# Two-layer block: joint attention, gated MLP, bidirectional recurrence, modulated output projection

A Trainium2 kernel in Tile, and a series of changes to it. Each change is traced through the code, then its result is given.

For each layer `z_phase` projects the input with fp16 high and low weight pairs and leaves queries, gated MLP outputs and recurrence planes in DRAM tiles such as `QSd`, `YAd` and `LRd`. `att_phase` walks `steps`, one for each (block, head) unit and pair of key tiles: `maxp` finds the row maxima, `scores` takes the exponential, and `attend` accumulates in PSUM `LAG = 3` steps later. Side generators are pumped between these at fixed rates: `lru_back` runs the backward recurrence and stores `YCd`, `wo_prep` loads the output weights, `ada_pe` computes the next layer's modulation, and `wo` with `affine` finishes a block. Each tag has a fixed number of slots, and a read waits only for writes that stand earlier in the code. In `att_phase`, `tc.manual_schedule` keeps the tensor, vector, scalar and gpsimd engines in code order.

## The inputs

The reference program's inputs, by name, type and shape:

~~~text
x: float32 [1, 2048, 1024]
c: float32 [1, 1024]
ctx: float32 [1, 256, 1024]
c_ctx: float32 [1024]
w_ada: float32 [2, 1024, 3072]
b_ada: float32 [2, 3072]
w_in: float32 [2, 1024, 2560]
a_norm_g: float32 [2, 256]
a_norm_b: float32 [2, 256]
a_ws: float32 [2, 4, 128, 128]
a_bs: float32 [2, 4, 128]
q_norm_g: float32 [2, 64]
k_norm_g: float32 [2, 64]
conv_w: float32 [2, 4, 256]
conv_b: float32 [2, 256]
lru_wr: float32 [2, 2, 4, 64, 64]
lru_br: float32 [2, 2, 256]
lru_wi: float32 [2, 2, 4, 64, 64]
lru_bi: float32 [2, 2, 256]
lru_lam: float32 [2, 2, 256]
w_o: float32 [2, 1024, 1024]
ln_g: float32 [2, 1024]
ln_b: float32 [2, 1024]
~~~

## The kernel

This version passes the check below. Parts that the changes do not touch are left out, as marked.

~~~python
import math
from contextlib import ExitStack
from types import SimpleNamespace
import concourse.bass as bass
import concourse.tile as tile
from concourse import mybir
from concourse._compat import with_exitstack
F32 = mybir.dt.float32
F16 = mybir.dt.float16
BF16 = mybir.dt.bfloat16
I32 = mybir.dt.int32
AF = mybir.ActivationFunctionType
OP = mybir.AluOpType
AX = mybir.AxisListType.X
PSUM = bass.MemoryType.PSUM
DRAM = bass.MemoryType.DRAM
D = 1024
KC = 8
SEQ = 2048
CTX = 256
TB = 256
NB = 1 + SEQ // TB
NKT = (CTX + SEQ) // 128
D_IN = 2560
ALPHA = (2.0 * 2) ** 0.25
LN_EPS = 1e-6
RMS_EPS = 1e-6
WS = 256.0
def rows_bcast(src, n, parts=128):
    return bass.AP(tensor=src.tensor, offset=src.offset, ap=[[0, parts], [1, n]])
class Router:
    def __init__(self, open_pool, groups):
        self.by = {}
        for i, tags in enumerate(groups):
            pool = open_pool(i)
            for t in tags.split():
                self.by[t] = pool
    def tile(self, shape, dtype, name, tag=None, bufs=None):
        kw = {} if bufs is None else {"bufs": bufs}
        return self.by[tag or name].tile(shape, dtype, name=name, tag=tag or name, **kw)
# ... lines 41 to 46 left out
):
    nc = tc.nc
    DEPTH = w_in.shape[0]
    V, S, G, T = nc.vector, nc.scalar, nc.gpsimd, nc.tensor
    cst = ctx.enter_context(tc.tile_pool(name="cst", bufs=1))
    dr = ctx.enter_context(tc.tile_pool(name="dr", bufs=1, space=DRAM))
    idF = cst.tile([128, 128], F32, name="idF")
    idH = cst.tile([128, 128], F16, name="idH")
    nhalf = cst.tile([128, 32], F32, name="nhalf")
    vcs = cst.tile([128, KC, 2], F32, name="vcs")
    adaT = [[cst.tile([128, KC, 2], F32, name=f"adaT{l}{j}") for j in range(2)] for l in range(DEPTH)]
    gate_d = [dr.tile([2, D], F32, name=f"gate_d{l}") for l in range(DEPTH)]
    x1_d = dr.tile([SEQ, D], F32, name="x1_d")
    c1_d = dr.tile([CTX, D], F32, name="c1_d")
    KK = cst.tile([128, 2, NKT, 128], F16, name="KK")
    KB = cst.tile([65, 2, NKT, 128], F16, name="KB")
    VX = cst.tile([128, NKT, 2, 130], F16, name="VX")
    MZ = [cst.tile([128, 2, 65], F16, name=f"MZ{i}") for i in range(3)]
    def rsq(pool, dst, src, scale, eps, n):
        t = pool.tile([128, n], F32, name="rsq_t", tag=f"rsq{n}", bufs=2)
        G.tensor_scalar(t, src, scale, eps, op0=OP.mult, op1=OP.add)
        G.tensor_tensor(dst, t, nhalf[:, :n], op=OP.pow)
    def consts_late():
        V.memset(nhalf, -0.5)
        V.tensor_copy(idH, idF)
        V.memset(VX[:, :, :, 128:129], 1.0)
        for m in MZ:
            V.memset(m, 0.0)
        G.memset(KB[64:65], 1.0)
    def ada_start():
        with tc.tile_pool(name="c0", bufs=1) as p, tc.tile_pool(name="c0p", bufs=1, space=PSUM) as pp:
            craw = p.tile([16, 128], F32, name="craw")
# ... lines 79 to 81 left out
            for j in range(2):
                for k in range(KC):
                    w = p.tile([128, 2, 512], F32, name=f"wada{j}{k}")
# ... lines 85 to 88 left out
            for j in range(2):
                bt = p.tile([2, D], F32, name=f"bt{j}")
                nc.scalar.dma_start(bt, rows_bcast(b_ada[0, j * D:(j + 1) * D], D, 2))
                bts.append(bt)
            iot = p.tile([128, 128], I32, name="iot")
# ... lines 94 to 96 left out
            cps = pp.tile([128, 2, KC], F32, name="cps")
            T.transpose(cps.rearrange("p i k -> p (i k)"), craw, idF[:16, :16])
            V.tensor_copy(vcs, cps.rearrange("p i k -> p k i"))
            for j in range(2):
                acc = pp.tile([2, 2, 512], F32, name=f"acc{j}")
# ... lines 102 to 104 left out
                row = p.tile([2, D], F32, name=f"row{j}")
                V.scalar_tensor_tensor(row, acc.rearrange("p a b -> p (a b)"), float(j), bts[j],
                                       op0=OP.add, op1=OP.add)
                tp = pp.tile([128, KC, 2], F32, name=f"tp{j}")
# ... lines 109 to 111 left out
    GRP = {"uv": (0, 512), "ag": (512, 512), "kv": (1024, 512), "bg": (1536, 512), "cc": (2048, 512)}
    def load_w(l, g, pool, stage):
        c0, w = GRP[g]
        wh = pool.tile([128, KC, w], F16, name=f"wh_{g}")
        wl = pool.tile([128, KC, w], F16, name=f"wl_{g}")
# ... lines 117 to 126 left out
    def open_ahead(l):
        def op(i):
            return wst.enter_context(tc.tile_pool(name=f"pre{l}_{i}", bufs=1, side="right", reuse_waits="tile"))
        pre[l] = Router(op, ["wh_cc wl_cc", "xhp xlp",
                             "gqk gsw ang anb lwh lwl wsh wsl pc sp t0 t1 t2 t3"][:3])
    def setup(l, stile, ptile, q):
# ... lines 133 to 140 left out
        gqk = K.gqk = pool.tile([128, 2, 64], F32, "gqk")
        q.dma_start(gqk[:, 0], rows_bcast(q_norm_g[l], 64))
        q.dma_start(gqk[:, 1], rows_bcast(k_norm_g[l], 64))
        K.ang = pool.tile([128, 256], F32, "ang")
        q.dma_start(K.ang, rows_bcast(a_norm_g[l], 256))
        K.anb = pool.tile([128, 256], F32, "anb")
# ... lines 147 to 153 left out
        pc = K.pc = pool.tile([128, 26], F32, "pc")
# ... lines 155 to 158 left out
        gsw = K.gsw = pool.tile([128, 2, 2, 2, 16], F32, "gsw")
# ... lines 160 to 163 left out
        sp = K.sp = pool.tile([128, 4], F32, "sp")
        t0, t1, t2, t3 = (pool.tile([128, 4], F32, f"t{i}") for i in range(4))
# ... lines 166 to 186 left out
        wsh = K.wsh = pool.tile([128, 4, 128], F16, "wsh")
        V.tensor_copy(wsh.rearrange("p g q -> p (g q)"), wsp)
        wsl = K.wsl = pool.tile([128, 4, 128], F16, "wsl")
        V.tensor_tensor(wsl.rearrange("p g q -> p (g q)"), wsp, wsh.rearrange("p g q -> p (g q)"),
                        op=OP.subtract)
        lwh = K.lwh = pool.tile([128, 2, 2, 2, 128], F16, "lwh")
        lwl = K.lwl = pool.tile([128, 2, 2, 2, 128], F16, "lwl")
# ... lines 194 to 206 left out
    def pump(gens, n):
        while n and gens:
            try:
                next(gens[0])
                n -= 1
            except StopIteration:
                gens.pop(0)
    def layer(l):
# ... lines 215 to 218 left out
        QSd = [dr.tile([128, 8, TB], F16, name=f"QSd{l}_{b}") for b in range(NB)]
        SBd = [dr.tile([128, 2, 512], F32, name=f"SBd{l}_{b}") for b in range(NB)]
        YAd = [dr.tile([128, 2, 2, TB], F16, name=f"YAd{l}_{b}") for b in range(NB)]
        YCd = [dr.tile([128, 2, 2, TB], F16, name=f"YCd{l}_{b}") for b in range(NB)]
        LRd = [dr.tile([4, 128, 2, TB], F32, name=f"LRd{l}_{b}") for b in range(NB)]
        full = lambda b: b > 0 or not last
        ysc = lambda b: 2.0 ** -4 if b else 2.0 ** -8
        lp = lctx.enter_context(tc.tile_pool(name=f"lp{l}", bufs=1))
        hbl = [None, None]
        hbc = lp.tile([128, 2], F32, name="hbc")
        def z_phase():
            st = ExitStack()
            def op(i):
                return st.enter_context(tc.tile_pool(name=f"z{l}_{i}", bufs=1, reuse_waits="tile"))
            def pop(i):
                return st.enter_context(tc.tile_pool(name=f"zps{l}_{i}", bufs=1, space=PSUM, reuse_waits="tile"))
# ... lines 235 to 238 left out
            K = SET[l]
# ... lines 240 to 242 left out
            def stage():
                t = stg[cnt[0] % len(stg)]
                cnt[0] += 1
                return zp.tile([128, 512], F32, name="wf", tag=t, bufs=dep.get(t, 1))
            order = ["cc", "ag", "kv", "uv", "bg"]
            def ada_gate():
                for h in range(2):
                    ps = pp.tile([2, 512], F32, name="gtp", tag="zps", bufs=4)
                    c0 = 2 * D + h * 512
                    for k in range(KC):
                        w = zp.tile([128, 512], F32, name="wga", tag="xm", bufs=2)
# ... lines 254 to 256 left out
                    bt = zp.tile([2, 512], F32, name="gbt", tag="sbg")
# ... lines 258 to 260 left out
            W = Wt[l]
            rxb = [None] * NB
            hfl = [None, None]
            def lru(b):
                n = TB
                rx = rxb[b]
                xr = zp.tile([128, 2, n], F32, name="xr", tag="xr")
# ... lines 268 to 274 left out
                xrh = zp.tile([128, 2, n], F16, name="xrh", tag="xrh")
                V.tensor_copy(xrh, xr)
                xrl = zp.tile([128, 2, n], F16, name="xrl", tag="xrl")
# ... lines 278 to 280 left out
                for d in range(2):
                    gt = []
                    for gi in range(2):
                        ps = pp.tile([128, 2, n], F32, name="gps", tag="zc", bufs=2)
                        g = zp.tile([128, 2, n], F32, name=f"gt{gi}", tag=f"gt{gi}", bufs=1 + gi)
# ... lines 286 to 299 left out
                    th = zp.tile([128, 2, n], F32, name="th", tag="th")
                    S.activation(th, r, AF.Tanh)
                    a = zp.tile([128, 2, n], F32, name="lra", tag="lra", bufs=2)
# ... lines 303 to 309 left out
                    if d == 0:
                        h = r
                        hc = zp.tile([128, 2], F32, name="hc", tag="hc", bufs=2)
# ... lines 313 to 332 left out
            IW = 1.0 / WS
            xT = {}
            side, sets, late = [], [], []
            def start(g):
                if next(g, 0) is None:
                    side.append(g)
            def tick():
                for g in list(side):
                    if next(g, 0) == 0:
                        side.remove(g)
            def prep(b):
                ci = 0 if b else 1
                src = x_src[(b - 1) * TB:b * TB] if b else c_src
                xh = zp.tile([128, KC, n], F16, name="xh", tag="xh", bufs=2)
                xl = zp.tile([128, KC, n], F16, name="xl", tag="xl", bufs=2)
                xn = {}
                def xload(h):
                    for t in range(2):
                        xt = zp.tile([128, 512], F32, name="xn", tag="xn", bufs=3)
                        nc.sync.dma_start(xt, src[t * 128:(t + 1) * 128, h * 512:(h + 1) * 512])
                        xn[t, h] = xt
# ... lines 354 to 356 left out
                for k2 in range(KC // 2):
# ... lines 358 to 360 left out
                    tr = pp.tile([128, 2, n], F32, name="tr", tag="tr", bufs=2)
                    xm = zp.tile([128, 2, n], F32, name="xm", tag="xm", bufs=2)
# ... lines 363 to 374 left out
            def nat(xT_b, t, g, c0=0):
                xh, xl = xT_b
                wh, wl = W[g]
                w = 512 - c0
                ps = pp.tile([128, 512], F32, name="zps", tag="zps", bufs=4)
                ts = slice(t * 128, (t + 1) * 128)
                for k in range(KC):
                    T.matmul(ps[:, :w], xh[:, k, ts], wh[:, k, c0:], start=(k == 0), stop=False)
                    T.matmul(ps[:, :w], xh[:, k, ts], wl[:, k, c0:], start=False, stop=False)
                    T.matmul(ps[:, :w], xl[:, k, ts], wh[:, k, c0:], start=False, stop=(k == KC - 1))
                return ps
            def gmlp(b, uv, sag):
                mv = zp.tile([128, 2, 2], F32, name="mv", tag="mv")
                for t in range(2):
                    s6 = zp.tile([128, 6], F32, name="s6", tag="s6", bufs=2)
                    V.bn_stats(s6, uv[:, t, 256:512])
                    V.bn_aggr(mv[:, t], s6)
                rv = zp.tile([128, 2], F32, name="rv", tag="rv")
# ... lines 393 to 399 left out
                vhl = zp.tile([128, 2, 2, 256], F16, name="vhl", tag="vhl")
# ... lines 401 to 406 left out
                ga = pp.tile([128, 4, 2, 64], F32, name="ga", tag="zps", bufs=4)
# ... lines 408 to 418 left out
                yt = pp.tile([128, 2, n], F32, name="yt", tag="tr", bufs=2)
# ... lines 420 to 422 left out
                ya = zp.tile([128, 2, 2, n], F16, name="ya", tag="vhl")
# ... lines 424 to 426 left out
            def heads(b, qk, ss):
                h0 = 0 if full(b) else 8
                nh = 10 - h0
                rs = zp.tile([128, 2, 10], F32, name="rs", tag="rs")
                rt = zp.tile([128, 2, 10], F32, name="rt", tag="rt")
# ... lines 432 to 434 left out
                if full(b):
                    QS = zp.tile([128, 8, n], F16, name="QS", tag="QS")
                kcs, qcs = [], []
                for t in range(2):
# ... lines 439 to 441 left out
                    t1 = zp.tile([128, 10, 64], F32, name="t1", tag="t1")
# ... lines 443 to 446 left out
                    else:
                        rp = zp.tile([128, 2, 64], F32, name="rp", tag="rp")
                        r0 = (b - 1) * TB + t * 128
                        nc.sync.dma_start(rp, rope[r0:r0 + 128])
                        ct = zp.tile([128, 2, 64], F32, name="ct", tag="ct")
                        G.tensor_tensor(ct, rp[:, 0:1].to_broadcast([128, 2, 64]), K.gqk, op=OP.mult)
                        sn = zp.tile([128, 2, 64], F32, name="sn", tag="sn")
                        G.tensor_tensor(sn, rp[:, 1:2].to_broadcast([128, 2, 64]),
                                        K.gsw.rearrange("p a h s f -> p a (h s f)"), op=OP.mult)
                        t2 = zp.tile([128, 10, 64], F32, name="t2", tag="t2")
# ... lines 457 to 467 left out
                    kc = zp.tile([128, 2, 3, 64], F16, name="kc", tag="kc", bufs=2)
# ... lines 469 to 471 left out
                    if full(b):
                        qc = zp.tile([128, 8, 2, 64], F16, name="qc", tag="qc", bufs=2)
# ... lines 474 to 478 left out
                for t in range(2):
# ... lines 480 to 483 left out
                    kp = pp.tile([128, 2, 2, 128], F16, name="kp", tag="tr", bufs=2)
# ... lines 485 to 489 left out
                    if full(b):
                        qp = pp.tile([128, 8, 128], F16, name="qp", tag="tr", bufs=2)
# ... lines 492 to 496 left out
            def block(b, bi):
# ... lines 498 to 500 left out
                rx = zp.tile([128, 2, n + 3], F32, name="rx", tag="rx", bufs=2)
                rxb[b] = rx
                sg = zp.tile([128, 2, n], F32, name="sg", tag="sbg")
                wh, wl = W["cc"]
                for cc in range(4 if full(b) else 2):
                    ps = pp.tile([128, n], F32, name="cps", tag="zc", bufs=2)
# ... lines 507 to 532 left out
                qk = [zp.tile([128, 10, 64], F32, name=f"qk{t}", tag="qk", bufs=2) for t in range(2)]
                ss = zp.tile([128, 2, 10], F32, name="ss", tag="ss")
                if full(b):
                    sag = zp.tile([128, 2, 256], F32, name="sag", tag="sag", bufs=2)
# ... lines 537 to 544 left out
                for t in range(2):
# ... lines 546 to 554 left out
                    sq = zp.tile([128, 10, 64], F32, name="sq", tag="t1")
# ... lines 556 to 559 left out
                if full(b):
                    uv = zp.tile([128, 2, 512], F32, name="uv", tag="uv")
# ... lines 562 to 567 left out
                    for t in range(2):
                        sbg = zp.tile([128, 512], F32, name="sbg", tag="sbg")
# ... lines 570 to 574 left out
            with tc.manual_schedule(engines={nc.tensor.engine}):
# ... lines 576 to 579 left out
                if l == 0:
                    pump([load_w(l, "cc", pre[l], stage)], 100)
                    sets.append(setup(l, lambda sh, dt, nm: zp.tile(sh, dt, nm, tag="xm", bufs=2),
                                      lambda sh, dt, nm: pp.tile(sh, dt, nm, tag="tr", bufs=2), nc.scalar))
# ... lines 584 to 600 left out
        def att_phase():
            st = ExitStack()
            def op(i):
                return st.enter_context(tc.tile_pool(name=f"a{l}_{i}", bufs=1, reuse_waits="tile"))
            def pop(i):
                return st.enter_context(tc.tile_pool(name=f"aps{l}_{i}", bufs=1, space=PSUM, reuse_waits="tile"))
            p = Router(op, ["aQS aQB", "P Pl", "asb wad brow pxn pxm pm ol rc", "yB yt aya ayc", "OH OL",
                            "gB lng lnb r xw st6 amv arv anm rsq1"])
            pp = Router(pop, ["stp", "pv", "sps", "mm"])
            OH = p.tile([128, KC, D], F16, name="OH")
            OL = p.tile([128, KC, D], F16, name="OL")
            gB = p.tile([128, 2, D], F32, name="gB")
            lng = p.tile([128, D], F32, name="lng")
            lnb = p.tile([128, D], F32, name="lnb")
            PE, DV, PO = range(3)
            vt = [0.0, 0.0, 0.0]
            def use(e, cost):
                vt[e] = max(vt[e], vt[PE]) + cost
            def less_busy(cv, cg):
                v = max(vt[DV], vt[PE]) + cv <= max(vt[PO], vt[PE]) + cg
                use(DV if v else PO, cv if v else cg)
                return V if v else G
            def lru_back(p):
                items = [(b, cc) for b in ([0] if full(0) else []) + list(range(NB - 1, 0, -1)) for cc in range(2)]
                lrs = {}
                def ld(b, cc):
                    lr = lrs[b, cc] = p.tile([128, 4, TB], F32, name="lr", tag="lr", bufs=2)
                    na = 4 if b else 3
                    nc.sync.dma_start(lr[:, 0:na], LRd[b][0:na, :, cc].rearrange("a p t -> p a t"))
                ld(*items[0])
                for i, (b, cc) in enumerate(items):
                    if i + 1 < len(items):
                        ld(*items[i + 1])
                    yield
                    lr = lrs.pop((b, cc))
                    if b == 0:
                        hb = lr[:, 2]
                    else:
                        hb = p.tile([128, TB], F32, name="hb", tag=f"hb{cc}", bufs=2)
                        V.tensor_tensor_scan(hb[:, ::-1], lr[:, 2, ::-1], lr[:, 3, ::-1], hbl[cc],
                                             op0=OP.mult, op1=OP.add)
                        hbl[cc] = hb[:, 0:1]
                        use(DV, 0.35)
                    yield
                    G.tensor_tensor(lr[:, 0], lr[:, 0], hb, op=OP.add)
                    G.tensor_tensor(lr[:, 0], lr[:, 0], lr[:, 1], op=OP.mult)
                    use(PO, 1.4)
                    yield
                    yc = p.tile([128, 2, TB], F16, name="yc", tag="yc", bufs=2)
                    S.activation(yc[:, 0], lr[:, 0], AF.Copy, scale=ysc(b))
                    yield
                    V.scalar_tensor_tensor(yc[:, 1], lr[:, 0], ysc(b), yc[:, 0], op0=OP.mult, op1=OP.subtract)
                    use(DV, 0.33)
                    nc.sync.dma_start(YCd[b][:, :, cc], yc)
            def wo_prep():
                wfs = {}
                def ld(k):
                    wfs[k] = p.tile([128, D], F32, name="wof", tag="xw", bufs=2)
                    nc.sync.dma_start(wfs[k], w_o[l, k * 128:(k + 1) * 128])
                ld(0)
                ld(1)
                nc.sync.dma_start(gB[:, 0], rows_bcast(gate_d[l][0], D))
                if full(0):
                    nc.sync.dma_start(gB[:, 1], rows_bcast(gate_d[l][1], D))
                nc.sync.dma_start(lng, rows_bcast(ln_g[l], D))
                nc.sync.dma_start(lnb, rows_bcast(ln_b[l], D))
                for _ in range(3):
                    yield
                for k in range(KC):
                    S.activation(OH[:, k], wfs[k], AF.Copy, scale=WS)
                    yield
                    for q in range(2):
                        qs = slice(q * 512, (q + 1) * 512)
                        V.scalar_tensor_tensor(OL[:, k, qs], wfs[k][:, qs], WS, OH[:, k, qs],
                                               op0=OP.mult, op1=OP.subtract)
                        use(DV, 0.6)
                        yield
                    if k + 2 < KC:
                        ld(k + 2)
                G.tensor_scalar(gB[:, 0], gB[:, 0], 2.0 ** -4, 1.0, op0=OP.mult, op1=OP.mult)
                use(PO, 1.0)
            units = [(b, h) for b in range(1, NB) for h in range(8)]
            if full(0):
                first = [(0, h) for h in range(8)]
                m = len(units) - 8
                units = (units[:m + 4] + first[0:3] + units[m + 4:m + 5] + first[3:6] + units[m + 5:m + 6]
                         + first[6:8] + units[m + 6:])
            blk, sbs, yas = {}, {}, {}
            def load(b):
                QS = p.tile([128, 8, TB], F16, name="aQS", tag="aQS", bufs=2)
                nc.sync.dma_start(QS, QSd[b])
                QB = p.tile([65, 8, TB], F16, name="aQB", tag="aQB", bufs=2)
                nc.sync.dma_start(QB[0:64], QSd[b][0:64])
                blk[b] = (QS, QB)
            def load_sb(b):
                sb = p.tile([128, 2, 512], F32, name="asb", tag="asb", bufs=2)
                nc.sync.dma_start(sb, SBd[b])
                sbs[b] = sb
            def load_ya(b):
                ya = p.tile([128, 2, 2, TB], F16, name="aya", tag="aya", bufs=2)
                nc.sync.dma_start(ya, YAd[b])
                yc = p.tile([128, 2, 2, TB], F16, name="ayc", tag="ayc", bufs=2)
                nc.sync.dma_start(yc, YCd[b])
                yas[b] = (ya, yc)
            def maxp(u):
                b, h = units[u]
                if h == 0:
                    load(b)
                QS, QB = blk[b]
                kv = h // 4
                nk = CTX + SEQ if b else CTX
                mz = MZ[u % 3]
                for t in range(2):
                    pm = p.tile([128, 5], F32, name="pm", tag="pm", bufs=4)
                    i = 0
                    for k0 in range(0, nk, 512):
                        w = min(512, nk - k0)
                        ps = pp.tile([128, 512], F32, name="sps", tag="sps", bufs=3)
                        T.matmul(ps[:, :w], QS[:, h, t * 128:(t + 1) * 128],
                                 KK[:, kv].rearrange("p a b -> p (a b)")[:, k0:k0 + w], start=True, stop=True)
                        V.tensor_reduce(pm[:, i:i + 1], ps[:, :w], axis=AX, op=OP.max)
                        use(PE, w / 2370)
                        use(DV, 0.06 + w / 960)
                        i += 1
                        if i < 5 or t == 0:
                            yield
                    V.tensor_reduce(mz[:, t, 64:65], pm[:, :i], axis=AX, op=OP.max, negate=True)
                    use(DV, 0.08)
                for _ in range(5):
                    yield
                mp = pp.tile([65, TB], F32, name="mp", tag="sps", bufs=3)
                for t in range(2):
                    T.matmul(mp[:, t * 128:(t + 1) * 128], mz[:, t], idH, start=True, stop=True)
                S.copy(QB[64:65, h], mp[64:65])
            def ada_pe(l2):
                for j in (1, 0, 2):
                    for h in range(2):
                        c0 = j * D + h * 512
                        acc = pp.tile([2, 512], F32, name="acc", tag="mm", bufs=1)
                        brow = p.tile([128, 512], F32, name="brow", tag="brow")[0:2]
                        nc.sync.dma_start(brow, rows_bcast(b_ada[l2, c0:c0 + 512], 512, 2))
                        ws = {}
                        def ld(k):
                            ws[k] = p.tile([128, 512], F32, name="wad", tag="wad", bufs=3)
                            nc.sync.dma_start(ws[k], w_ada[l2, k * 128:(k + 1) * 128, c0:c0 + 512])
                        for k in range(3):
                            ld(k)
                        yield
                        yield
                        for k in range(KC):
                            T.matmul(acc, vcs[:, k], ws[k], start=(k == 0), stop=(k == KC - 1))
                            use(PE, 0.86)
                            if k + 3 < KC:
                                ld(k + 3)
                            yield
                        V.scalar_tensor_tensor(brow, acc, float(j == 1), brow, op0=OP.add, op1=OP.add)
                        use(DV, 0.6)
                        if j == 2:
                            nc.sync.dma_start(gate_d[l2][:, h * 512:(h + 1) * 512], brow)
                            yield
                            continue
                        yield
                        yield
                        tp = pp.tile([128, 4, 2], F32, name="atp", tag="sps", bufs=3)
                        for k in range(4):
                            T.transpose(tp[:, k], brow[:, k * 128:(k + 1) * 128], idF[:2, :2])
                        V.tensor_copy(adaT[l2][j][:, 4 * h:4 * h + 4], tp)
            def prep_ahead(l2, b, pool):
                xh = pool.tile([128, KC, TB], F16, name="xhp")
                xl = pool.tile([128, KC, TB], F16, name="xlp")
                for t in range(2):
                    ts = slice(t * 128, (t + 1) * 128)
                    xt = p.tile([128, D], F32, name="pxn", tag="pxn")
# ... lines 774 to 777 left out
                    for q in range(2):
                        tr = pp.tile([128, 4, 128], F32, name="ptr", tag="sps", bufs=3)
                        xm = p.tile([128, 4, 128], F32, name="pxm", tag="pxm")
# ... lines 781 to 796 left out
            def load_w_ahead(l2, g, pool):
                c0, w = GRP[g]
                wh = pool.tile([128, KC, w], F16, name=f"wh_{g}")
                wl = pool.tile([128, KC, w], F16, name=f"wl_{g}")
                Wt[l2][g] = (wh, wl)
                ws = {}
                def ld(k):
                    ws[k] = p.tile([128, 512], F32, name="wfp", tag="wad", bufs=3)
                    nc.sync.dma_start(ws[k], w_in[l2, k * 128:(k + 1) * 128, c0:c0 + w])
                ld(0)
                ld(1)
                for k in range(KC):
# ... lines 809 to 811 left out
                    yield
                    S.activation(wh[:, k], ws[k], AF.Copy, scale=WS)
                    yield
                    V.scalar_tensor_tensor(wl[:, k], ws[k], WS, wh[:, k], op0=OP.mult, op1=OP.subtract)
                    use(DV, 0.6)
            yBs, pvs, pls, exps = {}, {}, {}, []
            wos, lnq, outs, done = [], [], [], set()
            tail = [0]
            def scores(u, j):
                b, h = units[u]
                QS, QB = blk[b]
                kv = h // 4
                if j == 0 and h == 0:
                    load_sb(b)
                if j == 0 and h == 7:
                    load_ya(b)
                ps = pp.tile([128, 2, TB], F32, name="stp", tag="stp", bufs=2)
                for i in range(2):
                    kt = 2 * j + i
                    T.matmul(ps[:, i], KK[:, kv, kt], QS[:, h], start=True, stop=False)
                    T.matmul(ps[:, i], KB[:, kv, kt], QB[:, h], start=False, stop=True)
                use(PE, 0.44)
                P = p.tile([128, 2, TB], F32, name="P", tag="P", bufs=PB)
                S.activation(P, ps, AF.Exp)
                exps.append((u, j, P))
            def low():
                u, j, P = exps.pop(0)
                Ph = P.bitcast(BF16).rearrange("p i (t c) -> p i t c", c=2)[:, :, :, 1]
                Pl = p.tile([128, 2, TB], F16, name="Pl", tag="Pl", bufs=PB - 1)
                less_busy(0.6, 1.23).tensor_tensor(Pl, P, Ph, op=OP.subtract)
                pls[u, j] = (Ph, Pl)
            def attend(u, j):
                b, h = units[u]
                kv = h // 4
                npr = NKT // 2 if b else 1
                if j == 0:
                    pvs[u] = pp.tile([128, 2, 130], F32, name="pv", tag="pv", bufs=2)
                pv = pvs[u]
                Ph, Pl = pls.pop((u, j))
                for i in range(2):
                    kt = 2 * j + i
                    for t in range(2):
                        ts = slice(t * 128, (t + 1) * 128)
                        first = j == 0 and i == 0 and t == 0
                        end = j == npr - 1 and i == 1 and t == 1
                        T.matmul(pv[:, t, 0:129], Ph[:, i, ts], VX[:, kt, kv, 0:129], start=first,
                                 stop=False, skip_group_check=True)
                        T.matmul(pv[:, t, 64:129], Pl[:, i, ts], VX[:, kt, kv, 64:129], start=False,
                                 stop=end, skip_group_check=True)
                use(PE, 0.35)
                if j == npr - 1:
                    outs.append(head_out(u))
            def head_out(u):
                b, h = units[u]
                pv = pvs.pop(u)
                ol = p.tile([128, 2, 64], F32, name="ol", tag="ol", bufs=2)
                S.copy(ol, pv[:, :, 0:64])
                yield
                sb = sbs[b]
                if h == 0:
                    yBs[b] = p.tile([128, 2, 512], F32, name="yB", tag="yB", bufs=2)
                yB = yBs[b]
                rc = p.tile([128, 2], F32, name="rc", tag="rc", bufs=2)
                V.reciprocal(rc, pv[:, :, 128])
                V.tensor_tensor(ol, ol, pv[:, :, 64:128], op=OP.add)
                for t in range(2):
                    hs = slice(h * 64, (h + 1) * 64)
                    V.scalar_tensor_tensor(yB[:, t, hs], ol[:, t], rc[:, t:t + 1], sb[:, t, hs],
                                           op0=OP.mult, op1=OP.mult)
                use(DV, 0.7)
                if h == 7:
                    wos.append(wo(b))
            def wo(b):
                yB = yBs.pop(b)
                blk.pop(b)
                sbs.pop(b)
                ya, yc = yas.pop(b)
                ci = 0 if b else 1
                src = x_src[(b - 1) * TB:b * TB] if b else c_src
                dst = x_dst[(b - 1) * TB:b * TB] if b else c1_d
                yt = p.tile([128, 2, 4, TB], F16, name="yt", tag="yt", bufs=1)
                def ptile(shape, name):
                    if not tail[0]:
                        return pp.tile(shape, F32, name=name, tag="mm", bufs=1)
                    tail[0] += 1
                    return pp.tile(shape, F32, name=name, tag="sps", bufs=3)
                xts = []
                for t in range(2):
                    xt = p.tile([128, D], F32, name="xt", tag="xw", bufs=2)
# ... lines 901 to 904 left out
                for c2 in range(2):
                    ps = ptile([128, 2, TB], "ytp")
                    for i in range(2):
                        for t in range(2):
                            cc = 2 * c2 + i
                            T.transpose(ps[:, i, t * 128:(t + 1) * 128], yB[:, t, cc * 128:(cc + 1) * 128], idF)
                    use(PE, 0.44)
                    cs = slice(2 * c2, 2 * c2 + 2)
                    S.activation(yt[:, 0, cs], ps, AF.Copy, scale=ysc(b))
                    yield
                    V.scalar_tensor_tensor(yt[:, 1, cs], ps, ysc(b), yt[:, 0, cs], op0=OP.mult, op1=OP.subtract)
                    use(DV, 0.6)
                    yield
                    yield
                def chunk(hl, k, ts):
                    if k < 2:
                        return ya[:, hl, k, ts]
                    if k < 6:
                        return yt[:, hl, k - 2, ts]
                    return yc[:, hl, k - 6, ts]
                for t in range(2):
                    ts = slice(t * 128, (t + 1) * 128)
                    xt = xts[t]
                    r = p.tile([128, D], F32, name="r", tag="r", bufs=2)
                    st6 = p.tile([128, 2, 6], F32, name="st6", tag="st6", bufs=2)
                    for nh in range(2):
                        ns = slice(nh * 512, (nh + 1) * 512)
                        ps = ptile([128, 512], "wops")
                        for k in (0, 1, 6, 7, 2, 3, 4, 5):
                            T.matmul(ps, chunk(0, k, ts), OH[:, k, ns], start=(k == 0), stop=False)
                            T.matmul(ps, chunk(0, k, ts), OL[:, k, ns], start=False, stop=False)
                            T.matmul(ps, chunk(1, k, ts), OH[:, k, ns], start=False, stop=(k == 5))
                            use(PE, 0.65)
                            yield
                        V.tensor_tensor(r[:, ns], ps, gB[:, ci, ns], op=OP.mult)
                        V.scalar_tensor_tensor(r[:, ns], xt[:, ns], ALPHA, r[:, ns], op0=OP.mult, op1=OP.add)
                        use(DV, 1.2)
                        yield
                        V.bn_stats(st6[:, nh], r[:, ns])
                        use(DV, 0.6)
                        yield
                    lnq.append(affine(b, t, r, st6, dst[ts]))
            def affine(b, t, r, st6, dst):
                mv = p.tile([128, 2], F32, name="amv", tag="amv", bufs=2)
                V.bn_aggr(mv, st6)
                use(DV, 0.1)
                yield
                rv = p.tile([128, 1], F32, name="arv", tag="arv", bufs=2)
                rsq(p, rv, mv[:, 1:2], 1.0, LN_EPS, 1)
                use(PO, 0.7)
                yield
                yield
                nm = p.tile([128, 1], F32, name="anm", tag="anm", bufs=2)
                V.tensor_scalar(nm, mv[:, 0:1], rv, -1.0, op0=OP.mult, op1=OP.mult)
                use(DV, 0.13)
                yield
                for q in range(4):
                    qs = slice(q * 256, (q + 1) * 256)
                    S.activation(r[:, qs], r[:, qs], AF.Identity, bias=nm, scale=rv)
                    yield
                    e = less_busy(0.4, 0.79)
                    e.tensor_tensor(r[:, qs], r[:, qs], lng[:, qs], op=OP.mult)
                    yield
                    e = less_busy(0.4, 0.79)
                    e.tensor_tensor(r[:, qs], r[:, qs], lnb[:, qs], op=OP.add)
                    yield
                nc.sync.dma_start(dst, r)
                if t:
                    done.add(b)
            LAG = 3
            PB = 5
            steps = [(u, j) for u, (b, h) in enumerate(units) for j in range(NKT // 2 if b else 1)]
            mx = [maxp(u) for u in range(len(units))]
            def upto(u):
                while len(units) - len(mx) <= u and mx:
                    try:
                        next(mx[0])
                    except StopIteration:
                        mx.pop(0)
            class Rate:
                def __init__(self, rate):
                    self.rate, self.due = rate, 0.0
                def __call__(self, gens):
                    self.due += self.rate
                    n = int(self.due)
                    self.due -= n
                    pump(gens, n)
            begin, need = {}, {}
            for s, (u, j) in enumerate(steps):
                begin.setdefault(u, s)
            total = 0
            for u, (b, h) in enumerate(units):
                total += 14 if b else 7
                need[u] = total + 1
            pumped, due = need[1], 0.0
            def pace(s):
                nonlocal pumped, due
                u0 = steps[s][0]
                rate = 0.0
                for u in range(u0 + 1, min(u0 + 5, len(units))):
                    rate = max(rate, (need[u] - pumped) / max(begin[u] - 2 - s, 1))
                due += rate
                n = int(due)
                due -= n
                pumped += n
                pump(mx, n)
            rights = ExitStack()
            lrp = rights.enter_context(tc.tile_pool(name=f"lr{l}", bufs=1, side="right", reuse_waits="tile"))
            def ahead():
                rights.close()
                if last:
                    return
                while adas or 1 not in done:
                    yield
                open_ahead(l + 1)
                for g in (prep_ahead(l + 1, 1, pre[l + 1]), load_w_ahead(l + 1, "cc", pre[l + 1]),
                          setup(l + 1, lambda sh, dt, nm: p.tile(sh, dt, nm, tag="wad", bufs=3),
                                lambda sh, dt, nm: pp.tile(sh, dt, nm, tag="sps", bufs=3), nc.sync)):
                    for a in g:
                        yield
            backs, preps, later = [lru_back(lrp)], [wo_prep()], [ahead()]
            adas = [] if last else [ada_pe(l + 1)]
            rwo, rln, rback, rprep, rlater = (Rate(x) for x in (0.8, 0.5, 1.6, 0.6, 0.6))
            with tc.manual_schedule(engines={nc.tensor.engine, nc.vector.engine, nc.scalar.engine,
                                             nc.gpsimd.engine}):
                upto(1)
                for s in range(len(steps) + LAG):
                    if s < len(steps):
                        u, j = steps[s]
                        if j == 0:
                            upto(u)
                        scores(u, j)
                        pace(s)
                    for g in list(outs):
                        pump([g], 1)
                    outs[:] = [g for g in outs if g.gi_frame is not None]
                    if len(exps) > 1 or s >= len(steps):
                        if exps:
                            low()
                    if s >= LAG:
                        attend(*steps[s - LAG])
                    rwo(wos)
                    rln(lnq)
                    if adas:
                        pump(adas, 1)
                        if s == 70:
                            pump(adas, 1000)
                    rback(backs)
                    rprep(preps)
                    if s == 60:
                        pump(backs, 1000)
                        pump(preps, 1000)
                    if s > 60:
                        rlater(later)
                pump(outs, 100)
                pump(later, 10000)
                tail[0] = 1
                while wos or lnq:
                    pump(wos, 1)
                    pump(lnq, 1)
            st.close()
        z_phase()
# ... lines 1067 to 1069 left out
    SET = [SimpleNamespace() for _ in range(DEPTH)]
# ... lines 1071 to 1078 left out
_INS = ['x', 'c', 'ctx', 'c_ctx', 'w_ada', 'b_ada', 'w_in', 'a_norm_g', 'a_norm_b', 'a_ws', 'a_bs',
        'q_norm_g', 'k_norm_g', 'conv_w', 'conv_b', 'lru_wr', 'lru_br', 'lru_wi', 'lru_bi', 'lru_lam',
        'w_o', 'ln_g', 'ln_b']
_OUTS = [((1, 2048, 1024), 'float32')]
def rope_table(n=SEQ, grid_w=64, theta=10000.0, nf=16):
    import numpy as np
    pos = np.arange(n)
    inv = np.power(np.float32(theta), -np.arange(nf, dtype=np.float32) / np.float32(nf)).astype(np.float32)
    tab = np.zeros((n, 2, 2, 2, nf), np.float32)
    for half, idx in enumerate((pos // grid_w, pos % grid_w)):
        ang = idx.astype(np.float32)[:, None] * inv
        co, si = np.cos(ang), np.sin(ang)
        tab[:, 0, half, 0], tab[:, 0, half, 1] = co, co
        tab[:, 1, half, 0], tab[:, 1, half, 1] = -si, si
    return tab.reshape(n, 2, 64)
def kernel(**inputs):
# ... lines 1095 to 1101 left out
    for name in _INS + ["rope"]:
        a = rope_table() if name == "rope" else _np.ascontiguousarray(inputs[name])
        arrays[f"in_{name}_dram"] = a
        args.append(nc.dram_tensor(f"in_{name}_dram", a.shape, _mybir.dt.from_np(a.dtype), kind="ExternalInput").ap())
    for i, (shape, dtype) in enumerate(_OUTS):
        dt = _mybir.dt.from_np(_np.dtype(dtype))
        args.append(nc.dram_tensor(f"out_{i}_dram", shape, dt, kind="ExternalOutput").ap())
# ... lines 1109 to 1113 left out
~~~

## The check

Each version is built for the chip and then run in the instruction-level simulator with its race detector on. The run must end, and the outputs must be finite and agree with the reference within bounds. A version can fail by a data race (a PSUM bank conflict among them), a semaphore race, a deadlock, NaN or inf, wrong values, a read of memory that it has not written, or a refusal by the build. The simulator fills memory that was never written with NaN and refuses most reads of bytes that still belong to an earlier tile. Tile gives a tile its slot at its first write; tiles of one tag take their slots in the order in which the code first writes them, while other ready work may be reordered; a deadlock over slots is found when the kernel is built.

## Change 1, to the kernel above

~~~diff
--- before.py
+++ after.py
@@ -624,34 +624,43 @@
                 items = [(b, cc) for b in ([0] if full(0) else []) + list(range(NB - 1, 0, -1)) for cc in range(2)]
                 lrs = {}
                 def ld(b, cc):
-                    lr = lrs[b, cc] = p.tile([128, 4, TB], F32, name="lr", tag="lr", bufs=2)
+                    lr = lrs[b, cc] = p.tile([128, 4, TB], F32, name="lr", tag="lr", bufs=3)
                     na = 4 if b else 3
                     nc.sync.dma_start(lr[:, 0:na], LRd[b][0:na, :, cc].rearrange("a p t -> p a t"))
                 ld(*items[0])
-                for i, (b, cc) in enumerate(items):
-                    if i + 1 < len(items):
+                n, hbs, ycs = len(items), {}, {}
+                for i in range(n + 3):
+                    if i + 1 < n:
                         ld(*items[i + 1])
-                    yield
-                    lr = lrs.pop((b, cc))
-                    if b == 0:
-                        hb = lr[:, 2]
-                    else:
-                        hb = p.tile([128, TB], F32, name="hb", tag=f"hb{cc}", bufs=2)
-                        V.tensor_tensor_scan(hb[:, ::-1], lr[:, 2, ::-1], lr[:, 3, ::-1], hbl[cc],
-                                             op0=OP.mult, op1=OP.add)
-                        hbl[cc] = hb[:, 0:1]
-                        use(DV, 0.35)
-                    yield
-                    G.tensor_tensor(lr[:, 0], lr[:, 0], hb, op=OP.add)
-                    G.tensor_tensor(lr[:, 0], lr[:, 0], lr[:, 1], op=OP.mult)
-                    use(PO, 1.4)
-                    yield
-                    yc = p.tile([128, 2, TB], F16, name="yc", tag="yc", bufs=2)
-                    S.activation(yc[:, 0], lr[:, 0], AF.Copy, scale=ysc(b))
-                    yield
-                    V.scalar_tensor_tensor(yc[:, 1], lr[:, 0], ysc(b), yc[:, 0], op0=OP.mult, op1=OP.subtract)
-                    use(DV, 0.33)
-                    nc.sync.dma_start(YCd[b][:, :, cc], yc)
+                    if 0 <= i - 3:
+                        b, cc = items[i - 3]
+                        hb, yc = hbs.pop((b, cc)), ycs.pop((b, cc))
+                        V.scalar_tensor_tensor(yc[:, 1], hb, ysc(b), yc[:, 0], op0=OP.mult, op1=OP.subtract)
+                        use(DV, 0.33)
+                        nc.sync.dma_start(YCd[b][:, :, cc], yc)
+                    if 0 <= i - 2 < n:
+                        b, cc = items[i - 2]
+                        yc = ycs[b, cc] = p.tile([128, 2, TB], F16, name="yc", tag="yc", bufs=2)
+                        S.activation(yc[:, 0], hbs[b, cc], AF.Copy, scale=ysc(b))
+                    if 0 <= i - 1 < n:
+                        b, cc = items[i - 1]
+                        lr, hb = lrs.pop((b, cc)), hbs[b, cc]
+                        G.tensor_tensor(hb, lr[:, 0], hb if b else lr[:, 2], op=OP.add)
+                        G.tensor_tensor(hb, hb, lr[:, 1], op=OP.mult)
+                        use(PO, 1.4)
+                    if i < n:
+                        b, cc = items[i]
+                        lr = lrs[b, cc]
+                        hb = hbs[b, cc] = p.tile([128, TB], F32, name="hb", tag="hb", bufs=4)
+                        if b:
+                            V.tensor_tensor_scan(hb[:, ::-1], lr[:, 2, ::-1], lr[:, 3, ::-1], hbl[cc],
+                                                 op0=OP.mult, op1=OP.add)
+                            if b > 1:
+                                hc = p.tile([128, 1], F32, name="hbk", tag=f"hbk{cc}", bufs=2)
+                                V.tensor_copy(hc, hb[:, 0:1])
+                                hbl[cc] = hc
+                            use(DV, 0.4)
+                    yield
             def wo_prep():
                 wfs = {}
                 def ld(k):
@@ -681,10 +690,7 @@
                 use(PO, 1.0)
             units = [(b, h) for b in range(1, NB) for h in range(8)]
             if full(0):
-                first = [(0, h) for h in range(8)]
-                m = len(units) - 8
-                units = (units[:m + 4] + first[0:3] + units[m + 4:m + 5] + first[3:6] + units[m + 5:m + 6]
-                         + first[6:8] + units[m + 6:])
+                units = [(0, h) for h in range(8)] + units
             blk, sbs, yas = {}, {}, {}
             def load(b):
                 QS = p.tile([128, 8, TB], F16, name="aQS", tag="aQS", bufs=2)
@@ -823,7 +829,7 @@
                 kv = h // 4
                 if j == 0 and h == 0:
                     load_sb(b)
-                if j == 0 and h == 7:
+                if j == (6 if b else 0) and h == 7:
                     load_ya(b)
                 ps = pp.tile([128, 2, TB], F32, name="stp", tag="stp", bufs=2)
                 for i in range(2):
@@ -972,6 +978,7 @@
                 if t:
                     done.add(b)
             LAG = 3
+            s0 = 8 if full(0) else 0
             PB = 5
             steps = [(u, j) for u, (b, h) in enumerate(units) for j in range(NKT // 2 if b else 1)]
             mx = [maxp(u) for u in range(len(units))]
@@ -996,7 +1003,7 @@
             for u, (b, h) in enumerate(units):
                 total += 14 if b else 7
                 need[u] = total + 1
-            pumped, due = need[1], 0.0
+            pumped, due = need[0], 0.0
             def pace(s):
                 nonlocal pumped, due
                 u0 = steps[s][0]
@@ -1024,10 +1031,10 @@
                         yield
             backs, preps, later = [lru_back(lrp)], [wo_prep()], [ahead()]
             adas = [] if last else [ada_pe(l + 1)]
-            rwo, rln, rback, rprep, rlater = (Rate(x) for x in (0.8, 0.5, 1.6, 0.6, 0.6))
+            rwo, rln, rback, rprep, rlater = (Rate(x) for x in (0.8, 0.5, 0.33, 0.45, 0.6))
             with tc.manual_schedule(engines={nc.tensor.engine, nc.vector.engine, nc.scalar.engine,
                                              nc.gpsimd.engine}):
-                upto(1)
+                upto(0)
                 for s in range(len(steps) + LAG):
                     if s < len(steps):
                         u, j = steps[s]
@@ -1043,18 +1050,19 @@
                             low()
                     if s >= LAG:
                         attend(*steps[s - LAG])
-                    rwo(wos)
+                    if not preps:
+                        rwo(wos)
                     rln(lnq)
                     if adas:
                         pump(adas, 1)
-                        if s == 70:
+                        if s == 70 + s0:
                             pump(adas, 1000)
                     rback(backs)
                     rprep(preps)
-                    if s == 60:
+                    if s == 66 + s0:
                         pump(backs, 1000)
                         pump(preps, 1000)
-                    if s > 60:
+                    if s > 66 + s0:
                         rlater(later)
                 pump(outs, 100)
                 pump(later, 10000)
~~~

The change software-pipelines `lru_back`, moves block 0's units to the front, slows `rback` and `rprep`, delays `load_ya` for later blocks, and gates `rwo` on `preps`. Two things are to be checked: whether `lru_back` has written `YCd[0]` in full before `load_ya(0)` reads it, and whether no `acc` of `ada_pe` is still accumulating in the single `mm` slot when `wo(0)` first writes a tile there.

`rback` pumps `lru_back` 0.33 times a step. The new loop stores `items[i - 3]`, so the halves of `YCd[0]` go out on calls 4 and 5, at s = 12 and s = 15. `load_ya(0)` runs at head 7, j = 0, which is s = 7. The read precedes both writes in the code, waits for neither and takes unwritten DRAM. Only a run would show that; the next fault stops the build.

`wo_prep` yields 27 times, so at 0.45 a step `preps` empties on call 28, s = 62. `wo(0)`, queued at s = 12, gets its first pump at s = 64. `adas` has then had 64 calls. Four groups of 12 calls and one of 11 put the sixth group's matmuls on calls 62 to 69, so its `acc` holds `mm`.

`mm` has one slot. The transposes into `ytp` enter the tensor order ahead of call 69 and wait for that slot. `acc` frees it after `V.scalar_tensor_tensor(brow, acc, ...)`, which needs matmul k = 7. `tc.manual_schedule` keeps that matmul behind the transposes, so neither moves.

Verdict: it deadlocks.

Result: the version deadlocked.

~~~text
DeadlockException: Deadlock detected!
Tile aya_10165 (needed by I-10166, InstDMACopy from kernel.py::707) is waiting for a slot of tag 'aya' (without tag= or offset=, a tile's tag is its name) of pool 'a0_3' (bufs=2); all of that tag's slots are held by aya_6338, aya_8368.
Tile aQS_9970 (needed by I-9971, InstDMACopy from kernel.py::697) is waiting for a slot of tag 'aQS' (without tag= or offset=, a tile's tag is its name) of pool 'a0_0' (bufs=2); all of that tag's slots are held by aQS_6211, aQS_8171.
Tile aQB_9972 (needed by I-9973, InstDMACopy from kernel.py::699) is waiting for a slot of tag 'aQB' (without tag= or offset=, a tile's tag is its name) of pool 'a0_0' (bufs=2); all of that tag's slots are held by aQB_6213, aQB_8173.
[cut]
~~~

## Change 2, to the kernel above

~~~diff
--- before.py
+++ after.py
@@ -624,7 +624,7 @@
                 items = [(b, cc) for b in ([0] if full(0) else []) + list(range(NB - 1, 0, -1)) for cc in range(2)]
                 lrs = {}
                 def ld(b, cc):
-                    lr = lrs[b, cc] = p.tile([128, 4, TB], F32, name="lr", tag="lr", bufs=2)
+                    lr = lrs[b, cc] = p.tile([128, 4, TB], F32, name="lr", tag="lr", bufs=3)
                     na = 4 if b else 3
                     nc.sync.dma_start(lr[:, 0:na], LRd[b][0:na, :, cc].rearrange("a p t -> p a t"))
                 ld(*items[0])
@@ -823,7 +823,7 @@
                 kv = h // 4
                 if j == 0 and h == 0:
                     load_sb(b)
-                if j == 0 and h == 7:
+                if b and j == 6 and h == 7:
                     load_ya(b)
                 ps = pp.tile([128, 2, TB], F32, name="stp", tag="stp", bufs=2)
                 for i in range(2):
@@ -885,6 +885,8 @@
                 yB = yBs.pop(b)
                 blk.pop(b)
                 sbs.pop(b)
+                if b == 0:
+                    load_ya(b)
                 ya, yc = yas.pop(b)
                 ci = 0 if b else 1
                 src = x_src[(b - 1) * TB:b * TB] if b else c_src
@@ -925,6 +927,8 @@
                 for t in range(2):
                     ts = slice(t * 128, (t + 1) * 128)
                     xt = xts[t]
+                    while len(lnq) > 1:
+                        yield
                     r = p.tile([128, D], F32, name="r", tag="r", bufs=2)
                     st6 = p.tile([128, 2, 6], F32, name="st6", tag="st6", bufs=2)
                     for nh in range(2):
@@ -972,6 +976,7 @@
                 if t:
                     done.add(b)
             LAG = 3
+            s0 = 8 if full(0) else 0
             PB = 5
             steps = [(u, j) for u, (b, h) in enumerate(units) for j in range(NKT // 2 if b else 1)]
             mx = [maxp(u) for u in range(len(units))]
@@ -996,7 +1001,7 @@
             for u, (b, h) in enumerate(units):
                 total += 14 if b else 7
                 need[u] = total + 1
-            pumped, due = need[1], 0.0
+            pumped, due = need[0], 0.0
             def pace(s):
                 nonlocal pumped, due
                 u0 = steps[s][0]
@@ -1024,10 +1029,10 @@
                         yield
             backs, preps, later = [lru_back(lrp)], [wo_prep()], [ahead()]
             adas = [] if last else [ada_pe(l + 1)]
-            rwo, rln, rback, rprep, rlater = (Rate(x) for x in (0.8, 0.5, 1.6, 0.6, 0.6))
+            rwo, rln, rback, rprep, rlater = (Rate(x) for x in (0.8, 0.5, 0.33, 0.45, 0.6))
             with tc.manual_schedule(engines={nc.tensor.engine, nc.vector.engine, nc.scalar.engine,
                                              nc.gpsimd.engine}):
-                upto(1)
+                upto(0)
                 for s in range(len(steps) + LAG):
                     if s < len(steps):
                         u, j = steps[s]
@@ -1043,18 +1048,23 @@
                             low()
                     if s >= LAG:
                         attend(*steps[s - LAG])
-                    rwo(wos)
+                    if not preps and not adas:
+                        rwo(wos)
+                        if len(wos) > 1:
+                            rwo(wos)
                     rln(lnq)
+                    if len(lnq) > 1:
+                        rln(lnq)
                     if adas:
                         pump(adas, 1)
-                        if s == 70:
+                        if s == 70 + s0:
                             pump(adas, 1000)
                     rback(backs)
                     rprep(preps)
-                    if s == 60:
+                    if s == 66 + s0:
                         pump(backs, 1000)
                         pump(preps, 1000)
-                    if s > 60:
+                    if s > 66 + s0:
                         rlater(later)
                 pump(outs, 100)
                 pump(later, 10000)
~~~

The change gives `lr` a third slot, slows `rback` and `rprep`, puts the forced pumps at `66 + s0` and `70 + s0`, moves the `load_ya` calls, and adds conditions on `wo` and `lnq`. Two things are to be checked: whether `YCd[1]` is completely written before `load_ya(1)` reads it at `j == 6`, and whether the two `aya` and `ayc` slots are released in the order blocks 7, 0 and 8 claim them.

`units` still starts with block 1, so its head 7 covers s = 63 to 71 and `load_ya(1)` runs at j = 6, s = 69. `lru_back` still yields four times per item and stores item i on call 4i + 5. Block 1 is items 16 and 17, stored on calls 69 and 73. Before s = 69 `rback` has run 69 times at 0.33, which makes 22 calls, enough for items 0 to 4. The forced `pump(backs, 1000)` comes at s = 66 + 8 = 74 in layer 0.

The DMA from `YCd[1]` therefore stands in the code ahead of both DMAs that fill it. A read waits only for earlier writes, so this one waits for none and takes memory that was never written, the whole tile.

For the slots, `pump` advances only `gens[0]`, so `wo(0)` calls `load_ya(0)` after `wo(7)` is fully issued. Of blocks 0 and 8, the first to claim takes block 6's slot and the other block 7's, whose readers stand earlier. That place holds. The NaN in `YCd[1]` is read by the DMA of `load_ya(1)` for `ayc`.

Verdict: it produces NaN or inf.

Result: the version produced NaN or inf.

~~~text
NonfiniteError: YCd0_1_237 has 131072 nan elements, 100%
~~~

## Change 3, to the kernel above

~~~diff
--- before.py
+++ after.py
@@ -624,34 +624,43 @@
                 items = [(b, cc) for b in ([0] if full(0) else []) + list(range(NB - 1, 0, -1)) for cc in range(2)]
                 lrs = {}
                 def ld(b, cc):
-                    lr = lrs[b, cc] = p.tile([128, 4, TB], F32, name="lr", tag="lr", bufs=2)
+                    lr = lrs[b, cc] = p.tile([128, 4, TB], F32, name="lr", tag="lr", bufs=3)
                     na = 4 if b else 3
                     nc.sync.dma_start(lr[:, 0:na], LRd[b][0:na, :, cc].rearrange("a p t -> p a t"))
                 ld(*items[0])
-                for i, (b, cc) in enumerate(items):
-                    if i + 1 < len(items):
+                n, hbs, ycs = len(items), {}, {}
+                for i in range(n + 3):
+                    if i + 1 < n:
                         ld(*items[i + 1])
-                    yield
-                    lr = lrs.pop((b, cc))
-                    if b == 0:
-                        hb = lr[:, 2]
-                    else:
-                        hb = p.tile([128, TB], F32, name="hb", tag=f"hb{cc}", bufs=2)
-                        V.tensor_tensor_scan(hb[:, ::-1], lr[:, 2, ::-1], lr[:, 3, ::-1], hbl[cc],
-                                             op0=OP.mult, op1=OP.add)
-                        hbl[cc] = hb[:, 0:1]
-                        use(DV, 0.35)
-                    yield
-                    G.tensor_tensor(lr[:, 0], lr[:, 0], hb, op=OP.add)
-                    G.tensor_tensor(lr[:, 0], lr[:, 0], lr[:, 1], op=OP.mult)
-                    use(PO, 1.4)
-                    yield
-                    yc = p.tile([128, 2, TB], F16, name="yc", tag="yc", bufs=2)
-                    S.activation(yc[:, 0], lr[:, 0], AF.Copy, scale=ysc(b))
-                    yield
-                    V.scalar_tensor_tensor(yc[:, 1], lr[:, 0], ysc(b), yc[:, 0], op0=OP.mult, op1=OP.subtract)
-                    use(DV, 0.33)
-                    nc.sync.dma_start(YCd[b][:, :, cc], yc)
+                    if 0 <= i - 3:
+                        b, cc = items[i - 3]
+                        hb, yc = hbs.pop((b, cc)), ycs.pop((b, cc))
+                        V.scalar_tensor_tensor(yc[:, 1], hb, ysc(b), yc[:, 0], op0=OP.mult, op1=OP.subtract)
+                        use(DV, 0.33)
+                        nc.sync.dma_start(YCd[b][:, :, cc], yc)
+                    if 0 <= i - 2 < n:
+                        b, cc = items[i - 2]
+                        yc = ycs[b, cc] = p.tile([128, 2, TB], F16, name="yc", tag="yc", bufs=2)
+                        S.activation(yc[:, 0], hbs[b, cc], AF.Copy, scale=ysc(b))
+                    if 0 <= i - 1 < n:
+                        b, cc = items[i - 1]
+                        lr, hb = lrs.pop((b, cc)), hbs[b, cc]
+                        G.tensor_tensor(hb, lr[:, 0], hb if b else lr[:, 2], op=OP.add)
+                        G.tensor_tensor(hb, hb, lr[:, 1], op=OP.mult)
+                        use(PO, 1.4)
+                    if i < n:
+                        b, cc = items[i]
+                        lr = lrs[b, cc]
+                        hb = hbs[b, cc] = p.tile([128, TB], F32, name="hb", tag="hb", bufs=4)
+                        if b:
+                            V.tensor_tensor_scan(hb[:, ::-1], lr[:, 2, ::-1], lr[:, 3, ::-1], hbl[cc],
+                                                 op0=OP.mult, op1=OP.add)
+                            if b > 1:
+                                hc = p.tile([128, 1], F32, name="hbk", tag=f"hbk{cc}", bufs=2)
+                                V.tensor_copy(hc, hb[:, 0:1])
+                                hbl[cc] = hc
+                            use(DV, 0.4)
+                    yield
             def wo_prep():
                 wfs = {}
                 def ld(k):
@@ -681,10 +690,7 @@
                 use(PO, 1.0)
             units = [(b, h) for b in range(1, NB) for h in range(8)]
             if full(0):
-                first = [(0, h) for h in range(8)]
-                m = len(units) - 8
-                units = (units[:m + 4] + first[0:3] + units[m + 4:m + 5] + first[3:6] + units[m + 5:m + 6]
-                         + first[6:8] + units[m + 6:])
+                units = [(0, h) for h in range(8)] + units
             blk, sbs, yas = {}, {}, {}
             def load(b):
                 QS = p.tile([128, 8, TB], F16, name="aQS", tag="aQS", bufs=2)
@@ -823,7 +829,7 @@
                 kv = h // 4
                 if j == 0 and h == 0:
                     load_sb(b)
-                if j == 0 and h == 7:
+                if b and j == 6 and h == 7:
                     load_ya(b)
                 ps = pp.tile([128, 2, TB], F32, name="stp", tag="stp", bufs=2)
                 for i in range(2):
@@ -885,6 +891,8 @@
                 yB = yBs.pop(b)
                 blk.pop(b)
                 sbs.pop(b)
+                if b == 0:
+                    load_ya(b)
                 ya, yc = yas.pop(b)
                 ci = 0 if b else 1
                 src = x_src[(b - 1) * TB:b * TB] if b else c_src
@@ -925,6 +933,8 @@
                 for t in range(2):
                     ts = slice(t * 128, (t + 1) * 128)
                     xt = xts[t]
+                    while len(lnq) > 1:
+                        yield
                     r = p.tile([128, D], F32, name="r", tag="r", bufs=2)
                     st6 = p.tile([128, 2, 6], F32, name="st6", tag="st6", bufs=2)
                     for nh in range(2):
@@ -972,6 +982,7 @@
                 if t:
                     done.add(b)
             LAG = 3
+            s0 = 8 if full(0) else 0
             PB = 5
             steps = [(u, j) for u, (b, h) in enumerate(units) for j in range(NKT // 2 if b else 1)]
             mx = [maxp(u) for u in range(len(units))]
@@ -996,7 +1007,7 @@
             for u, (b, h) in enumerate(units):
                 total += 14 if b else 7
                 need[u] = total + 1
-            pumped, due = need[1], 0.0
+            pumped, due = need[0], 0.0
             def pace(s):
                 nonlocal pumped, due
                 u0 = steps[s][0]
@@ -1024,10 +1035,10 @@
                         yield
             backs, preps, later = [lru_back(lrp)], [wo_prep()], [ahead()]
             adas = [] if last else [ada_pe(l + 1)]
-            rwo, rln, rback, rprep, rlater = (Rate(x) for x in (0.8, 0.5, 1.6, 0.6, 0.6))
+            rwo, rln, rback, rprep, rlater = (Rate(x) for x in (0.8, 0.5, 0.33, 0.45, 0.6))
             with tc.manual_schedule(engines={nc.tensor.engine, nc.vector.engine, nc.scalar.engine,
                                              nc.gpsimd.engine}):
-                upto(1)
+                upto(0)
                 for s in range(len(steps) + LAG):
                     if s < len(steps):
                         u, j = steps[s]
~~~

The change software-pipelines `lru_back`, puts block 0's units first, slows `rback` and `rprep`, calls `load_ya(0)` inside `wo`, and makes `wo` wait on `lnq`. Two things are to be checked: whether both halves of `YCd[0]` are written before `wo(0)` calls `load_ya(0)`, and whether `OH`, `OL` and `gB` are ready and `mm` is free of `ada_pe`'s `acc` when `wo(0)` needs them.

`lru_back` stores the halves of `YCd[0]` on calls 4 and 5, which 0.33 a step puts at s = 12 and s = 15. Step 7 is attended at s = 10 and `head_out` takes two pumps, so `rwo(wos)` first pumps `wo(0)` at s = 12, ahead of that step's `rback`. `load_ya(0)` thus precedes both stores and reads unwritten DRAM. That shows only in a run, and the build fails first.

`preps` has had five calls, so of `OH` only `OH[:, 0]` is written; `OH[:, 6]`, the third chunk read, follows at s = 48, another fault of the run. `lnq` is empty, so its `while` holds nothing back.

`mm` has one slot. `ada_pe` issues k = 0 of its second `acc` on call 15, s = 14, and k = 7 at s = 21. Any yields in the lines left out of `wo` decide whether its first transposes into `ytp` come at the pump of s = 12, 13 or 14. At 12 or 13, the second pair, `c2` = 1, comes at s = 16 or 17 and waits for this `acc`, whose later matmuls are behind it: a deadlock as well. At 14 they stand just ahead of k = 0, and `acc` waits for `V.scalar_tensor_tensor(yt[:, 1, cs], ps, ...)`, issued at s = 16. That waits behind `maxp`'s `V.tensor_reduce(pm[:, i:i + 1], ...)` of s = 15, whose matmul is behind `acc`'s k = 0. `tc.manual_schedule` fixes both engines' order, so no slot is freed.

Verdict: it deadlocks.

Result: the version deadlocked.

~~~text
DeadlockException: Deadlock detected!
Tile aya_10271 (needed by I-10272, InstDMACopy from kernel.py::707) is waiting for a slot of tag 'aya' (without tag= or offset=, a tile's tag is its name) of pool 'a0_3' (bufs=2); all of that tag's slots are held by aya_6530, aya_8491.
Tile aQS_10086 (needed by I-10087, InstDMACopy from kernel.py::697) is waiting for a slot of tag 'aQS' (without tag= or offset=, a tile's tag is its name) of pool 'a0_0' (bufs=2); all of that tag's slots are held by aQS_6211, aQS_8307.
Tile aQB_10088 (needed by I-10089, InstDMACopy from kernel.py::699) is waiting for a slot of tag 'aQB' (without tag= or offset=, a tile's tag is its name) of pool 'a0_0' (bufs=2); all of that tag's slots are held by aQB_6213, aQB_8309.
[cut]
~~~

## Change 4, to the kernel above

~~~diff
--- before.py
+++ after.py
@@ -624,7 +624,7 @@
                 items = [(b, cc) for b in ([0] if full(0) else []) + list(range(NB - 1, 0, -1)) for cc in range(2)]
                 lrs = {}
                 def ld(b, cc):
-                    lr = lrs[b, cc] = p.tile([128, 4, TB], F32, name="lr", tag="lr", bufs=2)
+                    lr = lrs[b, cc] = p.tile([128, 4, TB], F32, name="lr", tag="lr", bufs=3)
                     na = 4 if b else 3
                     nc.sync.dma_start(lr[:, 0:na], LRd[b][0:na, :, cc].rearrange("a p t -> p a t"))
                 ld(*items[0])
~~~

The change raises the slot count of tag `lr` in `lru_back` from two to three and alters nothing else. Two things are to be checked: whether the right-side pool `lr{l}` with its third slot fits in SBUF beside the other pools open during `att_phase`, and whether every part of an `lr` tile that `lru_back` reads was written by that tile's own `ld`, block 0's three-plane load included.

An `lr` tile takes 4 × 256 × 4 = 4096 bytes a partition. With four `hb` slots of 1 KiB and two `yc` slots of 1 KiB, the pool grows from 14 to 18 KiB. The tags of `att_phase` come to under 138 KiB with `PB = 5`, and `cst` to under 30, so these and the larger pool need under 186 KiB. The Trainium skill's SBUF page gives about 208 usable. `rights.close()` runs before `open_ahead(l + 1)`, whose `wh_cc`, `wl_cc`, `xhp` and `xlp` take 24 KiB of the right side, so layer l's 18 KiB does not stand beside them.

`ld` writes planes 0 to 3 when b > 0 and planes 0 to 2 for block 0. Plane 3 is read only by `V.tensor_tensor_scan`, in the branch for b > 0. Block 0 reads planes 0, 1 and 2, all from its own load.

`ld(*items[i + 1])` stands after item i - 1's last read, so two tiles are live at once. The third slot only lets a load start sooner; the order on the four engines of `tc.manual_schedule` and every dependence between writer and reader stay the same.

Verdict: it passes the check.

Result: the version passed the check.
